# A change to a kernel

A Trainium2 kernel in raw Bass for eight cores. Each change is traced through the code before it is run; then its result is given, and at the end why.

## The inputs

From the reference program:

~~~python
D_MODEL = 1024
BATCH = 1
SEQ = 512
DEPTH = 1
DEC_BATCH = 8
DEC_SEQ = 1
PAST_LEN = 512
PAGE_SIZE = 128
HEAD_DIM = 64
HEADS_PER_GROUP = 4
DIL_GROUPS = ((128, 1), (512, 4), (2048, 16))
N_ATT_GROUPS = len(DIL_GROUPS)
ATT_WIDTH = N_ATT_GROUPS * HEADS_PER_GROUP * HEAD_DIM
ATT_OUT = HEADS_PER_GROUP * HEAD_DIM
QBLOCK = 128
POOL_WINDOWS = (2, 4, 8, 16)
N_POOL_GROUPS = len(POOL_WINDOWS)
POOL_WIDTH = D_MODEL // 2
POOL_GROUP = POOL_WIDTH // N_POOL_GROUPS
POOL_BUF = max(POOL_WINDOWS) - 1
SSM_WIDTH = D_MODEL // 2
SSM_GROUP_CH = 16
SSM_GROUPS = SSM_WIDTH // SSM_GROUP_CH
SSM_STATE = 64
N_BRANCH = 3
IN_COLS = 3 * ATT_WIDTH + POOL_WIDTH + SSM_WIDTH + N_BRANCH * D_MODEL
SPLIT_POINTS = (ATT_WIDTH, 2 * ATT_WIDTH, 3 * ATT_WIDTH,
                3 * ATT_WIDTH + POOL_WIDTH, 3 * ATT_WIDTH + POOL_WIDTH + SSM_WIDTH)
D_FF = ((8 * D_MODEL + 3 * 256 - 1) // (3 * 256)) * 256
ALPHA = (2 * DEPTH) ** 0.25
BETA = (8 * DEPTH) ** -0.25
LN_EPS = 1e-5
~~~

The reference program's inputs, by name, type and shape, before any split over the cores:

~~~text
x_prompt: float32 [1, 512, 1024]
x_sample: float32 [8, 1, 1024]
cache_k_w128: float32 [1, 8, 128, 4, 64]
cache_v_w128: float32 [1, 8, 128, 4, 64]
cache_k_w512: float32 [1, 8, 512, 4, 64]
cache_v_w512: float32 [1, 8, 512, 4, 64]
cache_k_w2048: float32 [1, 8, 512, 4, 64]
cache_v_w2048: float32 [1, 8, 512, 4, 64]
state_pool: float32 [1, 8, 15, 512]
state_ssm_re: float32 [1, 8, 32, 64]
state_ssm_im: float32 [1, 8, 32, 64]
w_in: float32 [1, 1024, 6400]
pool_w: float32 [1, 4, 128, 128]
pool_scale: float32 [1, 512]
ssm_lambda_re: float32 [1, 32, 64]
ssm_lambda_im: float32 [1, 32, 64]
ssm_b_re: float32 [1, 32, 64, 16]
ssm_b_im: float32 [1, 32, 64, 16]
ssm_c_re: float32 [1, 32, 16, 64]
ssm_c_im: float32 [1, 32, 16, 64]
ssm_d: float32 [1, 512]
ssm_log_step: float32 [1, 32]
ssm_w_glu: float32 [1, 512, 512]
w_br_att: float32 [1, 256, 1024]
w_br_pool: float32 [1, 512, 1024]
w_br_ssm: float32 [1, 512, 1024]
w_out: float32 [1, 1024, 1024]
ln1_g: float32 [1, 1024]
ln1_b: float32 [1, 1024]
ffn_w_gate: float32 [1, 1024, 2816]
ffn_w_up: float32 [1, 1024, 2816]
ffn_w_down: float32 [1, 2816, 1024]
ln2_g: float32 [1, 1024]
ln2_b: float32 [1, 1024]
~~~

## The kernel

This version passes the check below. Parts that the changes do not touch are left out, as marked.

~~~python
import math
from contextlib import ExitStack
import numpy as np
import concourse.bass as bass
from concourse import mybir
F32 = mybir.dt.float32
I32 = mybir.dt.int32
ALU = mybir.AluOpType
ACT = mybir.ActivationFunctionType
AX = mybir.AxisListType
P = 128
CORES = 8
D = 1024
SEQ, DEC = 512, 8
KD = D // P
FF = 2816
KF = FF // P
# ... lines 18 to 22 left out
PBUF = 15
MIX = 512
ATT = N_GROUPS * HEADS * E
COL_K, COL_V, COL_POOL, COL_SSM, COL_GATE = ATT, 2 * ATT, 3 * ATT, 3 * ATT + MIX, 3 * ATT + 2 * MIX
CH = 8
OWN = SEQ // CH
T = OWN + 1
# ... lines 30 to 39 left out
HALF_COLS, QUART = D // 2, D // 4
WIDE = HALF_COLS + QUART
PAIRS = 16
DKEYS = (P, P, PAST // DILATION[2])
DK = sum(DKEYS)
DCOLS = DK + N_GROUPS
# ... lines 46 to 70 stand in the diff
INDEX = {name: n for n, (name, _, _) in enumerate(GROUPS)}
BLOCKS_OF = {name: k * len(panels) for name, k, panels in GROUPS}
FIRST = {}
for _name, _, _ in GROUPS:
    FIRST[_name] = sum(BLOCKS_OF[n] for n in FIRST)
N_BLOCKS = sum(BLOCKS_OF.values())
# ... lines 77 to 86 stand in the diff
    if _name in ROWS:
        assert FIRST[_name] % CHUNK == 0 and BLOCKS_OF[_name] % CHUNK == 0
        for _c in range(FIRST[_name] // CHUNK, (FIRST[_name] + BLOCKS_OF[_name]) // CHUNK):
            TILED_CHUNK[_c] = len(TILED_CHUNK) + 1
# ... lines 91 to 97 stand in the diff
VEC = {}
for _name, _n in (("ln1_g", 8), ("ln1_b", 8), ("ln2_g", 8), ("ln2_b", 8), ("pool_scale", 4), ("ssm_d", 4), ("lam_re", 16),
                  ("lam_im", 16), ("log_step", 16), ("h0_re", 16), ("h0_im", 16), ("rfix", 8)):
# ... lines 101 to 113 stand in the diff
    for i in range(N_CHUNKS):
        if i in starts:
            free = list(range(n, n + starts[i])) + free
            n += starts[i]
        slots.append(free.pop(0))
        free.append(slots[-1])
    return slots
def build(nc, io):
    ctx = ExitStack()
    with ctx:
        place = [((nc.sbuf_base + 31) // 32) * 32]
        def region(size):
            where = place[0]
            place[0] += (size + 31) // 32 * 32
# ... lines 128 to 133 stand in the diff
                self.start, self.next, self.end = region(size), 0, size
            def at(self, name, shape, dt=F32):
                t = at(name, shape, dt, self.start + self.next)
                self.next += (4 * int(np.prod(shape[1:])) + 31) // 32 * 32
                assert self.next <= self.end, (name, self.next)
                return t
        class Over:
            def __init__(self, start, end):
                self.next, self.end = start, end
            def at(self, name, shape):
                t = at(name, shape, F32, self.next)
                self.next += (4 * int(np.prod(shape[1:])) + 31) // 32 * 32
                assert self.next <= self.end, (name, self.next)
                return t
        ring_slots = [at(f"ring{n}", [P, CHUNK * P]) for n in range(RING0)]
# ... lines 149 to 155 stand in the diff
        std_t = at("std_t", [P, 2])
        rstd = at("rstd", [P, 2])
        eye2 = at("eye2", [P, P])
# ... lines 159 to 162 left out
        yp = at("yp", [P, 4, T])
        gel = at("gel", [P, 4, T])
        gtmp = at("gtmp", [P, 4, T])
        ys = at("ys", [P, 4, T])
        ya = at("ya", [P, 2, T])
# ... lines 168 to 179 left out
        early = Area(46 * 1024)
# ... lines 181 to 191 left out
        bt = early.at("bt", [P, 2, 4, P])
# ... lines 193 to 202 left out
        spool = at("spool", [PBUF, MIX])
        sel = at("sel", [PBUF, 4, T])
        ident = at("ident", [P, P])
        q_t = at("q_t", [P, 6, T])
        att = Area(41 * 1024)
# ... lines 208 to 213 left out
        pt = att.at("pt", [P, 2, 6 * P])
        kc = att.at("kc", [P, 2, DCOLS])
        cv = att.at("cv", [P, 3, 2 * P])
        qbd = att.at("qbd", [P, N_GROUPS, 2, HEADS])
# ... lines 218 to 231 stand in the diff
        def sem(name):
# ... lines 233 to 249 stand in the diff
            engine.wait_ge(drained[slot_of(name)], INDEX[name] // 2 + 1)
        def bank(name, n=0):
            return ps[:, 2 * slot_of(name) + n, :]
        def narrow(name, panels, width=T, first=0):
            return bank(name)[:, first:first + panels * width].rearrange("p (o t) -> p o t", o=panels)
        def both_banks(name, width=WIDE):
            return ps[:, 2 * slot_of(name):2 * slot_of(name) + 2, :].rearrange("p b c -> p (b c)")[:, 0:width]
        slots = chunk_slots()
        users = {}
# ... lines 259 to 269 stand in the diff
            def weights(i):
                turn = users[slots[i]].index(i)
                if turn:
                    before = users[slots[i]][turn - 1]
# ... lines 274 to 282 stand in the diff
                    sp.wait_ge(sem("h_done"), 4)
                    for t, src in ((g2, "g2"), (b2, "b2")):
                        sp.dma_start(t[:, :], io[src]).then_inc(sem("gb_in"), 16)
                sp.dma_start(ring_slots[slots[i]][:, :], io["stream"][i]).then_inc(sem(f"chunk_in{slots[i]}"), 16)
            def stack(ct):
                wait_drained(sp, f"U{ct}")
                sp.dma_start(io["scratch"][ct], u_ssm[:, ct, :]).then_inc(sem(f"u_out{ct}"), 16)
            def unstack(ct):
                sp.wait_ge(sem(f"u_out{ct}"), 16)
                sp.wait_ge(sem("stack_zeros"), 1)
# ... lines 293 to 298 left out
            half = CHUNK * P // 2
            sp.dma_start(ring_slots[0][:, 0:half], io["stream"][0][:, 0:half]).then_inc(sem("first_in"), 16)
            sp.dma_start(x[:, 0:2, :], io["x"][:, 0:2, :]).then_inc(sem("x_in0"), 16)
            for n in range(1, 4):
                sp.dma_start(x[:, 2 * n:2 * n + 2, :], io["x"][:, 2 * n:2 * n + 2, :]).then_inc(sem(f"x_in{n}"), 16)
            sp.dma_start(ring_slots[0][:, half:], io["stream"][0][:, half:]).then_inc(sem("chunk_in0"), 16)
# ... lines 305 to 317 left out
            for n in range(3):
                sp.wait_ge(sem("y_done"), n + 1)
                if n == 0:
                    sp.dma_start(io["out_yd"], yout[QUAD - 1::QUAD, HALF_COLS:]).then_inc(sem("y_sent"), 16)
                else:
                    part = slice(QUART * (n - 1), QUART * n)
                    sp.dma_start(io["out_y"][:, part], yout[:, part]).then_inc(sem("y_sent"), 16)
            sp.wait_ge(sem("y_sent"), 48)
        @block.gpsimd
        def _(pool):
            count = [0]
            tt = nc.gpsimd.tensor_tensor
            def link(ins):
                count[0] += 1
                ins.then_inc(sem("pool_seq"), 1)
                pool.wait_ge(sem("pool_seq"), count[0])
# ... lines 334 to 338 left out
            ins.then_inc(sem("stack_zeros"), 1)
            for n in range(4):
                pool.wait_ge(sem(f"x_in{n}"), 16)
# ... lines 342 to 349 stand in the diff
            for h in range(HEADS):
                r = slice(64 * (h % 2), 64 * (h % 2) + 64)
                ins = nc.gpsimd.tensor_copy(qbd[r, :, h // 2, h:h + 1],
# ... lines 353 to 361 left out
            wait_drained(pool, "POOL")
# ... lines 363 to 369 left out
        def _(pe):
            mm = nc.tensor.matmul
            def tr(out, in_):
                n = in_.partition_size()
                return nc.tensor.transpose(out, in_, ident[0:n, 0:n])
            def moves(name, j, k):
                if name[0] == "U" or name[:2] in ("K0", "V0"):
                    return [(x[:, k, 0:SPLIT], bank(name)[:, 0:SPLIT]), (x[:, k, SPLIT:COLS], bank(name, 1)[:, 0:COLS - SPLIT])]
                if name in ("K1", "V1"):
                    return [(x[:, k, PARTNER0:COLS], bank(name)[:, W1 * j:W1 * j + W1])]
# ... lines 380 to 451 stand in the diff
                        q = 2 * (k // 4) + g
                        mm(bank(name)[QUAD * q:QUAD * q + QUAD, P * (k % 4):P * (k % 4) + P], src[:, k, QUAD * g:QUAD * g + QUAD], eye2[:, :],
                           start=k % 4 == 0, stop=False, skip_group_check=True)
                for k in range(KD):
# ... lines 456 to 471 stand in the diff
                    ins = tr(ps[:, 5, P * b:P * b + P], xh[:, HALF_COLS + P * b:HALF_COLS + P * b + P])
                ins.then_inc(sem("x_turned"), 1)
                pe.wait_ge(sem("xh_done"), 2)
                for b, c in ((0, 4), (1, 6)):
                    tr(ps[:, c, 0:P], xh[:, P * b:P * b + P]).then_inc(sem("x_turned"), 1)
                wait_drained(pe, "OUT")
# ... lines 478 to 491 stand in the diff
                for kind, groups in ((0, 2), (1, TILES)):
                    ins = mm(ps[:, 5, 256 + 32 * kind:256 + 32 * kind + 6 * groups], same[:, kind, :],
                             rstat[:, kind, 0:groups, :].rearrange("p j s -> p (j s)"), start=True, stop=True)
                ins.then_inc(sem("stat_spread"), 1)
# ... lines 496 to 504 left out
            def state_in(ct):
# ... lines 506 to 509 left out
                for q in range(4):
                    for n in range(2):
                        c = 2 * T * (q % 2) + T * n
                        for g in range(2):
                            r = slice(E * g, E * g + E)
                            ins = mm(ps[r, 4 + q // 2, c:c + T], bt[:, n, q, r], ust[ct][:, 2 * q + g, :], start=True, stop=True)
# ... lines 516 to 523 stand in the diff
                    for hc in range(2):
                        src = v0[:, hc, P * kt:P * kt + P] if kt < 4 else (v1[:, hc, 0:P] if kt == 4 else v2[:, hc, 0:OWN])
                        n = OWN if kt == 5 else P
# ... lines 527 to 529 left out
            def scores(hc):
                if hc == 0:
                    pe.wait_ge(sem("vtok_copied"), 1)
                    wait_drained(pe, "KV2")
                    wait_drained(pe, "Q")
# ... lines 535 to 542 left out
            def turn(hc):
# ... lines 544 to 600 left out
            def pool_map():
                pe.wait_ge(sem("pt_copied"), 2)
                wait_drained(pe, "POOL")
# ... lines 604 to 607 left out
            def keep_warm(n):
                pe.wait_ge(sem("ones_set"), 1)
                for _ in range(n):
                    mm(ps[:, 6, 0:4 * T], ones[:, :], x_own[:, 0, 0:4, :].rearrange("p g t -> p (g t)"), start=True, stop=True)
            def warm_up():
                pe.wait_ge(sem("ones_set"), 1)
                for _ in range(IDLE["start"]):
# ... lines 615 to 637 stand in the diff
                    todo[s[0]](*s[1:])
            stats(1)
        @block.scalar
        def _(act):
            A = nc.scalar.activation
            def load(dst, src, name):
                act.dma_start(dst, src).then_inc(sem(name), 16)
# ... lines 645 to 649 left out
            A(par[:, 7, :], par[:, 5, :], ACT.Sin).then_inc(sem("sin_done"), 1)
            load(bb[:, :, :, :], io["b"], "b_in")
            load(ident[:, :], io["ident"], "ident_in")
            def loads(n):
# ... lines 654 to 668 left out
            def drain(name):
                wait_group(act, name)
                done = drained[slot_of(name)]
                if name[0] == "U" or name[:2] in ("K0", "V0"):
                    dst, n = {"U": u_ssm, "K": k0, "V": v0}[name[0]], int(name[-1])
# ... lines 674 to 677 left out
                    ins.then_inc(done, 1)
                elif name in ("K1", "V1"):
                    A((k1 if name == "K1" else v1)[:, :, :], narrow(name, 2, W1), ACT.Copy).then_inc(done, 1)
                elif name == "KV2":
                    A(k2[:, :, :], narrow(name, 2), ACT.Copy)
                    A(v2[:, :, :], narrow(name, 2, T, 2 * T), ACT.Copy).then_inc(done, 1)
                elif name == "Q":
                    A(q_t[:, :, :], narrow(name, 6), ACT.Copy).then_inc(done, 1)
                elif name == "POOL":
                    both = ps[:, 2 * slot_of(name):2 * slot_of(name) + 2, 0:4 * T].rearrange("p b (g w) -> p b g w", g=2)
# ... lines 688 to 694 stand in the diff
                act.wait_ge(sem("bt_turned"), ct + 1)
                if ct:
                    for g in range(2):
                        act.wait_ge(sem(f"v_formed{g}"), ct)
                A(bt[:, :, :, :].rearrange("p n q s -> p n (q s)"), ps[:, 6:8, :], ACT.Copy).then_inc(sem("bt_copied"), 1)
            def v_copy(ct):
# ... lines 701 to 704 left out
                A(vsb[:, :, :].rearrange("p (b q) c -> p b (q c)", b=2), ps[:, 4:6, 0:4 * T], ACT.Copy).then_inc(sem("v_copied"), 1)
            def vtok_copy():
# ... lines 707 to 709 left out
                A(v_tok[0:OWN, 5, :], ps[0:OWN, 6, 2 * P:4 * P], ACT.Copy).then_inc(sem("vtok_copied"), 1)
            def exp(hc):
# ... lines 712 to 714 left out
            def turned(hc):
# ... lines 716 to 718 left out
                A(pt[0:OWN, hc, 5 * P:6 * P], ps[0:OWN, 5, P:2 * P], ACT.Copy).then_inc(sem("pt_copied"), 1)
            def decode_exp():
# ... lines 721 to 723 left out
            def decode_turned():
# ... lines 725 to 728 left out
                A(cv[32:32 + N_GROUPS, 2, :], ps[32:32 + N_GROUPS, 7, P:3 * P], ACT.Copy).then_inc(sem("dp_copied"), 1)
            def ya_copy():
                act.wait_ge(sem("pv_formed"), 2)
                A(ya[:, :, :], ps[:, 4, 0:2 * T].rearrange("p (o t) -> p o t", o=2), ACT.Copy).then_inc(sem("ya_done"), 1)
            def gelu():
                act.wait_ge(sem("gel_in"), 1)
                A(gtmp[:, :, :], gtmp[:, :, :], ACT.Tanh, scale=math.sqrt(2 / math.pi)).then_inc(sem("gel_tanh"), 1)
            def std(n):
# ... lines 737 to 746 stand in the diff
                    for h in range(2):
                        k = 4 * h + b
# ... lines 749 to 790 stand in the diff
            V = nc.vector
            count = [0]
            told = {}
            def link(ins):
                count[0] += 1
                ins.then_inc(sem("dve_seq"), 1)
                dve.wait_ge(sem("dve_seq"), count[0])
            def tell(ins, name):
                told[name] = told.get(name, 0) + 1
                ins.then_inc(sem(name), 1)
                dve.wait_ge(sem(name), told[name])
# ... lines 802 to 818 left out
            def unit_square():
                both = par[:, PR:PR + 2, :]
# ... lines 821 to 828 left out
            def params():
# ... lines 830 to 833 left out
                def exp(out, a):
# ... lines 835 to 917 left out
            def scan(ct):
# ... lines 919 to 924 left out
                both = vsb[:, :, :].rearrange("p q (n c) -> p n q c", n=2)
# ... lines 926 to 934 left out
            def scores(hc):
# ... lines 936 to 953 left out
            def gelu():
                dve.wait_ge(sem("y_formed"), TILES)
# ... lines 956 to 964 left out
                tell(V.scalar_tensor_tensor(gel[:, :, :], gtmp[:, :, :], 1.0, gel[:, :, :], ALU.add, ALU.mult), "gel_done")
            def pool_scale():
                dve.wait_ge(sem("pm_formed"), 1)
                s = vec[:, VEC["pool_scale"]].unsqueeze(2).broadcast_to([P, 4, T])
                V.tensor_tensor(yp[:, :, :], ps[:, 5, 0:4 * T].rearrange("p (o t) -> p o t", o=4), s, ALU.mult).then_inc(sem("yp_done"), 1)
            def glu():
# ... lines 971 to 1009 stand in the diff
                V.bn_stats(stat[:, 0, :], bank(name)[:, 0:HALF_COLS])
                link(V.bn_stats(stat[:, 1, :], bank(name, 1)[:, 0:QUART]))
                tell(V.tensor_tensor(rstat[:, :, :, :], stat[:, :, :].unsqueeze(2).broadcast_to([P, 2, TILES, 6]),
                                     mask[:, :, :].unsqueeze(3).broadcast_to([P, 2, TILES, 6]), ALU.mult), "stat_done")
# ... lines 1014 to 1019 left out
            def norm_first():
                moments(0, "OUT")
                inverse(0)
                for i, part in enumerate(PARTS):
                    kind = 1 if i == 0 else 0
                    ins = V.tensor_scalar(xh[:, part], both_banks("OUT")[:, part], mv[:, kind, 0:1], rstd[:, kind:kind + 1],
                                          ALU.subtract, ALU.mult)
                    if i < 2:
                        ins.then_inc(sem("xh_done"), 1)
                    else:
                        ins.then_inc(drained[slot_of("OUT")], 1)
                view, dst = decode_column("x_turned", ps[:, 5, 0:2 * P], x1_t)
                g, b = (vec[:, VEC[f"ln1_{c}"]].rearrange("p (q b) -> p q b", q=TILES) for c in "gb")
                link(V.tensor_tensor(dst, view, g, ALU.mult))
                tell(V.tensor_tensor(dst, dst, b, ALU.add), "x1_dve")
                for b, c in ((1, 6), (3, 5)):
                    dve.wait_ge(sem("x_turned"), b + 2)
                    for h in range(2):
                        k = 4 * h + b
                        g, s = (vec[:, VEC[f"ln1_{v}"]][:, k:k + 1] for v in "gb")
                        ins = V.tensor_scalar(x1_t[:, k, 0:OWN], ps[:, c, OWN * h:OWN * h + OWN], g, s, ALU.mult, ALU.add)
                    ins.then_inc(sem("x1_dve"), 1)
            def swiglu(i):
# ... lines 1043 to 1055 stand in the diff
                for i, part in enumerate(PARTS):
                    kind = 1 if i == 0 else 0
                    V.scalar_tensor_tensor(yout[:, part], both_banks("DN")[:, part], mv[:, kind, 0:1], g2[:, part], ALU.subtract, ALU.mult
# ... lines 1059 to 1065 left out
            def averages():
                def step(s):
# ... lines 1068 to 1088 left out
                ins.then_inc(sem("xbar_done"), 1)
# ... lines 1090 to 1102 left out
            scores(0)
            scores(1)
            normalise(0)
            normalise(1)
# ... lines 1107 to 1117 stand in the diff
            norm_last()
def core_constants(core):
    j = np.arange(OWN)
    key_j, key_s = np.empty(SEQ, np.int64), np.empty(SEQ, np.int64)
# ... lines 1122 to 1129 left out
        at = 0
# ... lines 1131 to 1141 left out
    sel = np.zeros((PBUF, 4, T), np.float32)
# ... lines 1143 to 1165 left out
def core_inputs(core, a):
    xs = np.zeros((SEQ, D), np.float32)
    first = CH - 1 - core
# ... lines 1169 to 1198 left out
    return {n: np.ascontiguousarray(v, dtype=np.float32) for n, v in out.items()}
def weight_stream(a):
    blocks = []
# ... lines 1202 to 1208 stand in the diff
    s = np.concatenate(blocks).reshape(N_CHUNKS, CHUNK, P, P)
    return np.ascontiguousarray(s.transpose(0, 2, 1, 3).reshape(N_CHUNKS, P, CHUNK * P))
def kernel(**inputs):
# ... lines 1212 to 1219 left out
        return np.stack([r.results[c][name] for c in range(CORES)])
# ... lines 1221 to 1224 left out
    ys = joined("out_yd")
# ... lines 1226 to 1240 left out
~~~

## The check

Each version is built for the chip and then run in the instruction-level simulator with its race detector on. The run must end, and the outputs must be finite and agree with the reference within bounds. A version can fail by a data race, a semaphore race, a deadlock, NaN or inf, wrong values, a read of memory that it has not written, or a refusal by the build. The simulator fills memory that was never written with NaN and refuses most reads of bytes that still belong to an earlier tile.

## Change 1, to the kernel above

~~~diff
--- before.py
+++ after.py
@@ -46,25 +46,25 @@
 TILES = 4
 QUAD = P // TILES
 KORDER = (0, 4, 1, 5, 2, 6, 3, 7)
-FFW = 512
-N_FF = -(-FF // FFW)
+N_FF = KF // 2
 def group_table():
     win = "w_in"
     out = [(f"U{c}", KD, [(win, COL_SSM + P * c)]) for c in range(4)]
-    out += [(f"K0{h}", KD, [(win, COL_K + P * h)]) for h in range(2)]
-    out += [(f"V0{h}", KD, [(win, COL_V + P * h)]) for h in range(2)]
-    out += [("K1", KD, [(win, COL_K + 256 + P * h) for h in range(2)]),
-            ("V1", KD, [(win, COL_V + 256 + P * h) for h in range(2)]),
-            ("KV2", KD, [(win, c + 512 + P * h) for c in (COL_K, COL_V) for h in range(2)]),
-            ("Q", KD, [(win, P * n) for n in range(6)]),
-            ("POOL", KD, [(win, COL_POOL + P * g) for g in range(4)])]
-    for b, name in ((0, "GA"), (1, "GP"), (2, "GS")):
-        out += [(name, KD, [(win, COL_GATE + D * b + P * o) for o in range(8)])]
-    for name, w, k in (("BP", "w_br_pool", 4), ("GLU", "ssm_w_glu", 4), ("BA", "w_br_att", 2), ("BS", "w_br_ssm", 4), ("OUT", "w_out", KD)):
-        out += [(name, k, [(w, P * o) for o in range(4 if name == "GLU" else 8)])]
-    for i in range(N_FF - 1):
-        out += [(f"FF{i}", KD, [(w, FFW * i + P * q) for q in range(4) for w in ("ffn_w_gate", "ffn_w_up")])]
-    out += [(f"FF{N_FF - 1}", KD, [(w, FFW * (N_FF - 1) + P * h) for h in range(2) for w in ("ffn_w_gate", "ffn_w_up")])]
+    one = {f"{n}0{h}": (KD, [(win, c + P * h)]) for n, c in (("K", COL_K), ("V", COL_V)) for h in range(2)}
+    one["K1"] = (KD, [(win, COL_K + 256 + P * h) for h in range(2)])
+    one["V1"] = (KD, [(win, COL_V + 256 + P * h) for h in range(2)])
+    one["KV2"] = (KD, [(win, c + 512 + P * h) for c in (COL_K, COL_V) for h in range(2)])
+    one["Q"] = (KD, [(win, P * n) for n in range(6)])
+    one["POOL"] = (KD, [(win, COL_POOL + P * g) for g in range(4)])
+    for b, name in enumerate(("GA", "GP", "GS")):
+        for h in range(2):
+            one[f"{name}{h}"] = (KD, [(win, COL_GATE + D * b + 512 * h + P * o) for o in range(4)])
+    out += [(name, *one[name]) for name in ("K00", "Q", "K01", "K1", "V1", "V00", "KV2", "V01", "POOL", "GA0", "GA1", "GP0", "GP1", "GS0", "GS1")]
+    for name, w, k in (("BP0", "w_br_pool", 4), ("BP1", "w_br_pool", 4), ("BA0", "w_br_att", 2), ("GLU", "ssm_w_glu", 4),
+                       ("BA1", "w_br_att", 2), ("BS0", "w_br_ssm", 4), ("BS1", "w_br_ssm", 4)):
+        out += [(name, k, [(w, (512 if name[-1] == "1" else 0) + P * o) for o in range(4)])]
+    out += [("OUT", KD, [("w_out", P * o) for o in range(8)])]
+    out += [(f"FF{i}", KD, [(w, P * (2 * i + o)) for w in ("ffn_w_gate", "ffn_w_up") for o in range(2)]) for i in range(N_FF)]
     out += [("DN", KF, [("ffn_w_down", P * o) for o in range(8)])]
     return out
 GROUPS = group_table()
@@ -77,10 +77,7 @@
 CHUNK = 16
 N_CHUNKS = N_BLOCKS // CHUNK
 assert N_BLOCKS % CHUNK == 0
-ROWS = {name: (k, len(panels)) for name, k, panels in GROUPS
-        if name in ("GA", "GP", "GS", "BP", "BS", "BA", "OUT", "DN") or name[:2] == "FF"}
-def k_order(name):
-    return KORDER if name == "OUT" or name[:2] == "FF" else tuple(range(ROWS[name][0]))
+ROWS = {name: (k, len(panels)) for name, k, panels in GROUPS if name in ("OUT", "DN")}
 PANELS, PANEL_OF_CHUNK, TILED_CHUNK, LAST_TILED = {}, {}, {}, {}
 for _name, _k, _panels in GROUPS:
     _before = max(PANELS.values(), default=0)
@@ -91,7 +88,7 @@
             LAST_TILED[_name] = TILED_CHUNK[_c]
         PANELS[_name] = _before
     else:
-        PANELS[_name] = _before + max(len(_panels), 1)
+        PANELS[_name] = _before + len(_panels)
         for _j in range(len(_panels)):
             for _b in range(_k):
                 PANEL_OF_CHUNK[(FIRST[_name] + _j * _k + _b) // CHUNK] = _before + _j + 1
@@ -101,13 +98,12 @@
     _at = sum(s.stop - s.start for s in VEC.values())
     VEC[_name] = slice(_at, _at + _n)
 N_VEC = sum(s.stop - s.start for s in VEC.values())
-IDLE = {"start": 6, "m": 4, "x1": 4}
-AFTER = {"K01": [("bt", 0)], "V00": [("v", 0)], "V01": [("bt", 1)], "K1": [("v", 1)], "V1": [("bt", 2)], "KV2": [("v", 2)],
-         "Q": [("bt", 3)], "POOL": [("v", 3), ("vtok",)]}
-INSIDE = {("GA", 2): [("scores", 0)], ("GA", 6): [("scores", 1)], ("GP", 1): [("turn", 0)], ("GP", 4): [("turn", 1), ("dscores",)],
-          ("GS", 0): [("dturn",)], ("GS", 1): [("y",)], ("GS", 3): [("pm",)], ("GS", 4): [("pv",)]}
+IDLE = {"start": 6, "x1": 4}
+AFTER = {"K00": [("bt", 0)], "Q": [("v", 0), ("bt", 1)], "K01": [("v", 1)], "K1": [("bt", 2)], "V1": [("v", 2)], "V00": [("bt", 3)],
+         "KV2": [("v", 3)], "V01": [("vtok",)], "POOL": [("scores", 0)], "GA0": [("scores", 1)], "GA1": [("turn", 0)],
+         "GP0": [("turn", 1), ("dscores",)], "GP1": [("y",)], "GS0": [("dturn",)], "GS1": [("pm",), ("pv",)]}
 RING0 = 7
-AREAS = {"u": (9, 1), "x": (13, 2), "early": (25, 5)}
+AREAS = {"u": (9, 1), "x": (18, 2), "early": (27, 5)}
 def chunk_slots():
     free, slots, n = list(range(RING0)), [], RING0
     starts = {first: count for first, count in AREAS.values()}
@@ -128,6 +124,7 @@
             return where
         def at(name, shape, dt=F32, offset=None):
             where = region(4 * int(np.prod(shape[1:]))) if offset is None else offset
+            print(name, where, 4*int(np.prod(shape[1:])))
             return nc.alloc_sbuf_tensor_at(name, shape, dt, offset=where)
         class Area:
             def __init__(self, size):
@@ -149,7 +146,7 @@
         vec = at("vec", [P, N_VEC])
         ones = at("ones", [P, P])
         small = at("small", [P, 32])
-        tg = at("tg", [P, 3, WIDE])
+        tg = at("tg", [P, 24, T])
         stat = at("stat", [P, 2, 6])
         rstat = at("rstat", [P, 2, TILES, 6])
         mv = at("mv", [P, 2, 2])
@@ -218,14 +215,15 @@
         vd = att.at("vd", [P, 2, N_GROUPS])
         ptd = att.at("ptd", [P, 3, HEADS])
         late = Over(att.start, att.start + att.end)
-        z, wide, m = (late.at(n, [P, WIDE]) for n in ("z", "wide", "m"))
-        m_t = late.at("m_t", [P, KD, T])
+        z = late.at("z", [P, KD, T])
+        m = late.at("m", [P, KD, T])
+        wide = late.at("wide", [P, 4, T])
         xh = late.at("xh", [P, WIDE])
         x1_t = late.at("x1_t", [P, KD, T])
         f_t = late.at("f_t", [P, KF, T])
+        ft, fa = (late.at(n, [P, 2, 2 * T]) for n in ("ft", "fa"))
         yout = late.at("yout", [P, WIDE])
-        again = Over(att.start, att.start + 3 * 4 * WIDE)
-        ft, fa, fo = (again.at(n, [P, 2, 3 * P]) for n in ("ft", "fa", "fo"))
+        print('used to',place[0],'of',nc.sbuf_usable_end,'early',early.start,early.start+early.next,early.start+early.end,'late',late.next,late.end)
         assert place[0] <= nc.sbuf_usable_end, place[0]
         ps = ctx.enter_context(nc.psum_tensor("ps", [P, 8, 512], F32))
         sems = {}
@@ -233,17 +231,20 @@
             if name not in sems:
                 sems[name] = ctx.enter_context(nc.semaphore(name))
             return sems[name]
-        panel_done = sem("panel_done")
+        panel_done = [sem("panel_done0"), sem("panel_done1")]
         drained = [sem("drained0"), sem("drained1")]
         tile_done = [sem(f"tile_done{q}") for q in range(TILES)]
         def wait_tiles(engine, n):
             for q in range(TILES):
                 engine.wait_ge(tile_done[q], n)
+        def wait_panels(engine, n):
+            for g in range(2):
+                engine.wait_ge(panel_done[g], n)
         def wait_group(engine, name):
             if name in ROWS:
                 wait_tiles(engine, LAST_TILED[name])
             else:
-                engine.wait_ge(panel_done, PANELS[name])
+                wait_panels(engine, PANELS[name])
         def slot_of(name):
             return INDEX[name] % 2
         def wait_drained(engine, name):
@@ -259,11 +260,6 @@
         for i, n in enumerate(slots):
             users.setdefault(n, []).append(i)
         own = x_own[:, :, 0, :]
-        def ff_part(name, up):
-            if name == f"FF{N_FF - 1}":
-                both = ps[:, 2 * slot_of(name):2 * slot_of(name) + 2, 0:2 * P]
-                return both[:, :, P * up:P * up + P]
-            return both_banks(name).rearrange("p (a s c) -> p a s c", a=3, s=2)[:, :, up, :]
         block = ctx.enter_context(nc.Block())
         @block.sync
         def _(sp):
@@ -274,9 +270,9 @@
                     if before in TILED_CHUNK:
                         wait_tiles(sp, TILED_CHUNK[before])
                     else:
-                        sp.wait_ge(panel_done, PANEL_OF_CHUNK[before])
+                        wait_panels(sp, PANEL_OF_CHUNK[before])
                 elif i == AREAS["x"][0]:
-                    sp.wait_ge(panel_done, PANELS["V1"])
+                    wait_group(sp, "V01")
                     sp.wait_ge(sem("xbar_done"), 1)
                     sp.wait_ge(sem("own_done"), 1)
                 elif i == AREAS["early"][0]:
@@ -342,8 +338,8 @@
             nc.gpsimd.tensor_copy(own, x[:, :, OWN0:COLS]).then_inc(sem("own_done"), 1)
             pool.wait_ge(sem("ident_in"), 16)
             nc.gpsimd.tensor_scalar(eye2[:, :], ident[:, :], 2.0 * ALPHA, None, ALU.mult).then_inc(sem("eye_done"), 1)
+            wait_drained(pool, "V01")
             wait_drained(pool, "KV2")
-            wait_drained(pool, "Q")
             for g, (k, v, c) in enumerate(((k0, v0, SEQ), (k1, v1, 2 * OWN), (k2, v2, OWN))):
                 nc.gpsimd.tensor_copy(kc[:, :, DK + g:DK + g + 1], k[:, :, c:c + 1])
                 link(nc.gpsimd.tensor_copy(vd[:, :, g:g + 1], v[:, :, c:c + 1]))
@@ -380,72 +376,67 @@
                 if name == "POOL":
                     out = bank(name, j // 2)[:, 2 * T * (j % 2):2 * T * (j % 2) + 2 * T]
                     return [(x_own[:, k, 0:j + 2:j + 1, :], out.rearrange("p (n t) -> p n t", n=2))]
-                col = gel[:, k, :] if name == "GLU" else own[:, k, :]
-                return [(col, bank(name)[:, T * j:T * j + T])]
+                src = {"GLU": gel, "BP": yp, "BS": ys, "BA": ya, "FF": x1_t}.get(name.rstrip("0123456789"), own)
+                return [(src[:, k, :], bank(name)[:, T * j:T * j + T])]
             def start_group(name):
                 n = INDEX[name]
                 if n >= 2:
                     pe.wait_ge(drained[n % 2], n // 2)
             def gemm(name, blocks, panels):
                 start_group(name)
+                def halves(out, w, col, first, last):
+                    return [mm(out[64 * g:64 * g + 64], w[:, 64 * g:64 * g + 64], col, start=first, stop=last, skip_group_check=name == "POOL")
+                            for g in range(2)]
                 for j in range(panels):
-                    for k in range(blocks):
+                    for i, k in enumerate(KORDER if name == "FF0" else range(blocks)):
                         b = FIRST[name] + j * blocks + k
-                        i = b // CHUNK
+                        c = b // CHUNK
                         if b == 0:
                             pe.wait_ge(sem("first_in"), 16)
                         elif b % CHUNK == 0 or b == CHUNK // 2:
-                            pe.wait_ge(sem(f"chunk_in{slots[i]}"), 16 * (users[slots[i]].index(i) + 1))
+                            pe.wait_ge(sem(f"chunk_in{slots[c]}"), 16 * (users[slots[c]].index(c) + 1))
                         if name == "U0" and k % 2 == 0:
                             pe.wait_ge(sem(f"x_in{k // 2}"), 16)
-                        w = ring_slots[slots[i]][:, P * (b % CHUNK):P * (b % CHUNK) + P]
+                        if name == "FF0" and j == 0 and i % 2 == 0:
+                            pe.wait_ge(sem("x1_dve"), 1)
+                            pe.wait_ge(sem(("x1_act", "x1_dve")[i // 2 % 2]), (1, 2, 2, 3)[i // 2])
+                        w = ring_slots[slots[c]][:, P * (b % CHUNK):P * (b % CHUNK) + P]
                         for col, out in moves(name, j, k):
-                            ins = mm(out, w, col, start=k == 0, stop=k == blocks - 1, skip_group_check=name == "POOL")
+                            done = halves(out, w, col, i == 0, i == blocks - 1)
+                        if i == blocks - 1 and name != "POOL":
+                            for g in range(2):
+                                done[g].then_inc(panel_done[g], 1)
                     if name == "POOL":
-                        ins = mm(moves(name, j, 0)[0][1][:, 1, :], spool[:, P * j:P * j + P], sel[:, j, :], start=False, stop=True,
-                                 skip_group_check=True)
-                    ins.then_inc(panel_done, 1)
+                        done = halves(moves(name, j, 0)[0][1][:, 1, :], spool[:, P * j:P * j + P], sel[:, j, :], False, True)
+                        for g in range(2):
+                            done[g].then_inc(panel_done[g], 1)
             def tiled(name):
                 start_group(name)
                 blocks, panels = ROWS[name]
-                n = P * panels
-                half = n // 2
+                half = P * panels // 2
                 dec = QUART
-                src = {"BP": yp, "BS": ys, "BA": ya, "OUT": m_t, "DN": f_t}.get(name, x1_t if name[:2] == "FF" else own)
-                seeded = name in ("OUT", "DN")
-                if seeded:
-                    pe.wait_ge(sem("eye_done"), 1)
-                    residual(name, own if name == "OUT" else x1_t)
-                order = k_order(name)
-                for i, k in enumerate(order):
-                    b = FIRST[name] + i * panels
+                src = {"OUT": m, "DN": f_t}[name]
+                pe.wait_ge(sem("eye_done"), 1)
+                residual(name, own if name == "OUT" else x1_t)
+                for k in range(blocks):
+                    b = FIRST[name] + k * panels
                     c = b // CHUNK
                     if b % CHUNK == 0:
                         pe.wait_ge(sem(f"chunk_in{slots[c]}"), 16 * (users[slots[c]].index(c) + 1))
-                    if name == "OUT" and i % 4 == 0:
-                        pe.wait_ge(sem("mt_act"), 1)
-                        pe.wait_ge(sem("mt_dve"), i // 4 + 1)
-                    if name == "FF0" and i % 2 == 0:
-                        pe.wait_ge(sem("x1_dve"), 1)
-                        pe.wait_ge(sem(("x1_act", "x1_dve")[i // 2 % 2]), (1, 2, 2, 3)[i // 2])
-                    if name == "DN" and k % 4 == 0:
-                        if k == 4 * (N_FF - 1):
-                            turn_f(N_FF - 1)
-                        pe.wait_ge(sem("ft_done"), k // 4 + 1)
-                    w = ring_slots[slots[c]][:, P * (b % CHUNK):P * (b % CHUNK) + n]
-                    first, last = i == 0 and not seeded, i == blocks - 1
+                    if name == "OUT" and k % 4 == 0:
+                        pe.wait_ge(sem("m_done"), k // 4 + 1)
+                    if name == "DN" and k % 2 == 0:
+                        wait_drained(pe, f"FF{k // 2}")
+                    w = ring_slots[slots[c]][:, P * (b % CHUNK):P * (b % CHUNK) + P * panels]
                     for q in range(TILES):
                         h, g = q // 2, q % 2
                         mm(bank(name)[QUAD * q:QUAD * q + QUAD, 0:half], src[:, k, QUAD * g:QUAD * g + QUAD], w[:, half * h:half * h + half],
-                           start=first, stop=last, skip_group_check=seeded)
+                           start=False, stop=k == blocks - 1, skip_group_check=True)
                     for q in range(TILES):
-                        at_ = half * (q // 2) if name == f"FF{N_FF - 1}" else dec * q
-                        ins = mm(bank(name, 1)[QUAD * q:QUAD * q + QUAD, 0:dec], src[:, k, T - QUAD:T], w[:, at_:at_ + dec],
-                                 start=first, stop=last, skip_group_check=seeded)
+                        ins = mm(bank(name, 1)[QUAD * q:QUAD * q + QUAD, 0:dec], src[:, k, T - QUAD:T], w[:, dec * q:dec * q + dec],
+                                 start=False, stop=k == blocks - 1, skip_group_check=True)
                         if (b + panels) % CHUNK == 0:
                             ins.then_inc(tile_done[q], 1)
-                    for s in INSIDE.get((name, i), []):
-                        todo[s[0]](*s[1:])
             def residual(name, src):
                 for k in range(KD):
                     for g in range(2):
@@ -456,16 +447,6 @@
                     q = k // 2
                     mm(bank(name, 1)[QUAD * q:QUAD * q + QUAD, P * (k % 2):P * (k % 2) + P], src[:, k, T - QUAD:T], eye2[:, :],
                        start=k % 2 == 0, stop=False, skip_group_check=True)
-            def turn_m():
-                pe.wait_ge(sem("m_done"), 1)
-                for b in range(2):
-                    ins = tr(ps[:, 5, P * b:P * b + P], m[:, HALF_COLS + P * b:HALF_COLS + P * b + P])
-                ins.then_inc(sem("m_turned"), 1)
-                for n, c in enumerate((4, 6)):
-                    pe.wait_ge(sem("m_done"), n + 2)
-                    for b in range(2):
-                        ins = tr(ps[:, c, P * b:P * b + P], m[:, 2 * P * n + P * b:2 * P * n + P * b + P])
-                    ins.then_inc(sem("m_turned"), 1)
             def turn_x():
                 pe.wait_ge(sem("xh_done"), 1)
                 for b in range(2):
@@ -478,14 +459,6 @@
                 tr(ps[:, 7, 0:P], xh[:, 2 * P:3 * P]).then_inc(sem("x_turned"), 1)
                 pe.wait_ge(sem("x1_dve"), 1)
                 tr(ps[:, 5, 0:P], xh[:, 3 * P:4 * P]).then_inc(sem("x_turned"), 1)
-            def turn_f(i):
-                wait_drained(pe, f"FF{i}")
-                if i >= 2:
-                    pe.wait_ge(sem("ft_done"), i - 1)
-                c = 6 + i % 2
-                for b in range(3 if i < N_FF - 1 else 2):
-                    ins = tr(ps[:, c, P * b:P * b + P], fo[:, i % 2, P * b:P * b + P])
-                ins.then_inc(sem("f_turned"), 1)
             def stats(n):
                 pe.wait_ge(sem("same_in"), 32)
                 pe.wait_ge(sem("stat_done"), n + 1)
@@ -516,8 +489,8 @@
                             if q == 3 and n == 1:
                                 ins.then_inc(sem(f"v_formed{g}"), 1)
             def vtok():
-                wait_drained(pe, "V1")
                 wait_drained(pe, "KV2")
+                wait_drained(pe, "V01")
                 pe.wait_ge(sem("v_copied"), 4)
                 pe.wait_ge(sem("bt_copied"), 4)
                 for kt in range(6):
@@ -615,23 +588,18 @@
                     mm(ps[:, 6, 0:P], ones[:, :], ones[:, :], start=True, stop=True)
             todo = {"bt": turn_b, "v": state_in, "vtok": vtok, "scores": scores, "turn": turn, "dscores": decode_scores,
                     "dturn": decode_turn, "y": ssm_out, "pv": att_out, "pm": pool_map}
-            needs = {"KV2": [("own_done", 1)], "POOL": [("xbar_done", 1), ("const_in", 32)], "BP": [("yp_done", 1)], "GLU": [("gel_done", 1)],
-                     "BA": [("ya_done", 1)], "BS": [("ys_done", 1)]}
+            needs = {"KV2": [("own_done", 1)], "POOL": [("xbar_done", 1), ("const_in", 32)], "BP0": [("yp_done", 1)],
+                     "BA0": [("ya_done", 1)], "GLU": [("gel_done", 1)], "BS0": [("ys_done", 1)]}
             warm_up()
             for name, blocks, panels in GROUPS:
                 for s, v in needs.get(name, []):
                     pe.wait_ge(sem(s), v)
+                if name == "FF0":
+                    stats(0)
+                    keep_warm(IDLE["x1"])
+                    turn_x()
                 if name in ROWS:
-                    if name == "FF0":
-                        stats(0)
-                        keep_warm(IDLE["x1"])
-                        turn_x()
                     tiled(name)
-                    if name == "BS":
-                        keep_warm(IDLE["m"])
-                        turn_m()
-                    if name[:2] == "FF" and name != "FF0":
-                        turn_f(int(name[2:]) - 1)
                 else:
                     gemm(name, blocks, len(panels))
                 for s in AFTER.get(name, []):
@@ -688,7 +656,8 @@
                     A(upool[:, :, :].rearrange("p (b g) t -> p b g t", g=2), both[:, :, :, 0:T], ACT.Copy)
                     A(diff[:, :, :].rearrange("p (b g) t -> p b g t", g=2), both[:, :, :, T:2 * T], ACT.Copy).then_inc(done, 1)
                 elif name[0] == "G" and name != "GLU":
-                    A(tg[:, "APS".index(name[1]), :], both_banks(name), ACT.Tanh, scale=0.5).then_inc(done, 1)
+                    n = 8 * "APS".index(name[1]) + 4 * int(name[-1])
+                    A(tg[:, n:n + 4, :], narrow(name, 4), ACT.Tanh, scale=0.5).then_inc(done, 1)
                 elif name == "GLU":
                     A(gtmp[:, :, :], narrow(name, 4), ACT.Tanh, scale=0.25).then_inc(done, 1)
             def bt_copy(ct):
@@ -737,10 +706,6 @@
                 A(small[:, 16:17], small[:, 0:1], ACT.Sqrt)
                 act.wait_ge(sem("var_done"), n + 1)
                 A(std_t[:, :], mv[:, :, 1], ACT.Sqrt, bias=small[:, 0:1]).then_inc(sem("std_done"), 1)
-            def m_copy():
-                act.wait_ge(sem("m_turned"), 2)
-                A(m_t[:, :, 0:OWN].rearrange("p (h b) t -> p b h t", h=2)[:, 0:2],
-                  ps[:, 4, 0:2 * P].rearrange("p (b h t) -> p b h t", b=2, h=2), ACT.Copy).then_inc(sem("mt_act"), 1)
             def x1_copy():
                 for b, c in ((0, 4), (2, 7)):
                     act.wait_ge(sem("x_turned"), b + 2)
@@ -749,42 +714,21 @@
                         g, s = (vec[:, VEC[f"ln1_{v}"]][:, k:k + 1] for v in "gb")
                         ins = A(x1_t[:, k, 0:OWN], ps[:, c, OWN * h:OWN * h + OWN], ACT.Identity, bias=s, scale=g)
                     ins.then_inc(sem("x1_act"), 1)
-            def f_tanh(i):
-                name = f"FF{i}"
-                wait_group(act, name)
-                if i >= 2:
-                    wait_drained(act, f"FF{i - 2}")
-                src = ff_part(name, 0)
-                dst = ft[:, i % 2, 0:src.shape[1] * P].rearrange("p (a c) -> p a c", c=P)
-                A(dst, src, ACT.Tanh, scale=0.5).then_inc(sem("f_tanh"), 1)
-            def f_copy(i):
-                act.wait_ge(sem("f_turned"), i + 1)
-                c = 6 + i % 2
-                if i < N_FF - 1:
-                    A(f_t[:, 4 * i:4 * i + 4, 0:OWN].rearrange("p (h b) t -> p b h t", h=2),
-                      ps[:, c, 0:2 * P].rearrange("p (b h t) -> p b h t", b=2, h=2), ACT.Copy)
-                    A(f_t[:, 4 * i:4 * i + 4, OWN:T], ps[:, c, 2 * P:3 * P].rearrange("p (q r) -> p q r", q=TILES)[:, :, QUAD - 1:QUAD],
-                      ACT.Copy).then_inc(sem("ft_done"), 1)
-                else:
-                    A(f_t[:, 4 * i:4 * i + 2, 0:OWN], ps[:, c, 0:P].rearrange("p (h t) -> p h t", h=2), ACT.Copy)
-                    A(f_t[:, 4 * i:4 * i + 2, OWN:T], ps[:, c, P:2 * P].rearrange("p (h r) -> p h r", h=2)[:, :, QUAD - 1:QUAD],
-                      ACT.Copy).then_inc(sem("ft_done"), 1)
-            for step in ("U0", (loads, 0), "U1", (loads, 1), "U2", (loads, 2), "U3", (loads, 3), "K00", "K01", (bt_copy, 0), "V00", (v_copy, 0), "V01", (bt_copy, 1),
-                         "K1", (v_copy, 1), "V1", (bt_copy, 2), "KV2", (v_copy, 2), "Q", (bt_copy, 3), "POOL", (v_copy, 3),
-                         (vtok_copy,), (exp, 0), (exp, 1), "GA", (turned, 0), (turned, 1), (decode_exp,), "GP",
-                         (decode_turned,), (gelu,), (ya_copy,), "GS", "GLU"):
+            for step in ("U0", (loads, 0), "U1", (loads, 1), "U2", (loads, 2), "U3", (loads, 3), "K00", (bt_copy, 0), "Q", (v_copy, 0),
+                         (bt_copy, 1), "K01", (v_copy, 1), "K1", (bt_copy, 2), "V1", (v_copy, 2), "V00", (bt_copy, 3), "KV2", (v_copy, 3),
+                         "V01", (vtok_copy,), "POOL", (exp, 0), "GA0", (exp, 1), "GA1", (turned, 0), "GP0", (turned, 1), (decode_exp,),
+                         "GP1", (gelu,), "GS0", (decode_turned,), "GS1", (ya_copy,), "GLU"):
                 if isinstance(step, str):
                     drain(step)
                 else:
                     step[0](*step[1:])
-            m_copy()
             std(0)
             x1_copy()
             for i in range(N_FF):
-                f_tanh(i)
-                if i:
-                    f_copy(i - 1)
-            f_copy(N_FF - 1)
+                wait_group(act, f"FF{i}")
+                if i >= 2:
+                    wait_drained(act, f"FF{i - 2}")
+                A(ft[:, i % 2, :], bank(f"FF{i}")[:, 0:2 * T], ACT.Tanh, scale=0.5).then_inc(sem("f_tanh"), 1)
             std(1)
         @block.vector
         def _(dve):
@@ -971,39 +915,26 @@
                 wait_drained(dve, "GLU")
                 tell(V.scalar_tensor_tensor(ys[:, :, :], gtmp[:, :, :], 1.0, gel[:, :, :], ALU.add, ALU.mult), "ys_done")
             def branch(name):
+                h = int(name[-1])
                 wait_group(dve, name)
-                n = "APS".index(name[1])
-                wait_drained(dve, ("GA", "GP", "GS")[n])
-                done = drained[slot_of(name)]
-                if name == "BP":
+                wait_drained(dve, f"G{name[1:]}")
+                n = 8 * "APS".index(name[1]) + 4 * h
+                gate, out, done = tg[:, n:n + 4, :], slice(4 * h, 4 * h + 4), drained[slot_of(name)]
+                if name == "BP0":
                     dve.wait_ge(sem("pv_formed"), 2)
                     dve.wait_ge(sem("kv_sent"), 16 * 6)
-                    V.scalar_tensor_tensor(z[:, :], tg[:, n, :], 1.0, both_banks(name), ALU.add, ALU.mult).then_inc(done, 1)
-                    wait_drained(dve, name)
-                if name == "BA":
-                    V.scalar_tensor_tensor(wide[:, :], tg[:, n, :], 1.0, both_banks(name), ALU.add, ALU.mult).then_inc(done, 1)
-                    wait_drained(dve, name)
-                    link(V.tensor_tensor(z[:, :], wide[:, :], z[:, :], ALU.add))
-                if name == "BS":
-                    for i, part in enumerate(PARTS):
-                        ins = V.scalar_tensor_tensor(wide[:, part], tg[:, n, part], 1.0, both_banks(name)[:, part], ALU.add, ALU.mult)
-                        if i < 2:
-                            link(ins)
-                        else:
-                            ins.then_inc(done, 1)
-                            wait_drained(dve, name)
-                        tell(V.scalar_tensor_tensor(m[:, part], wide[:, part], 0.25, z[:, part], ALU.mult, ALU.add), "m_done")
+                dst = z[:, out, :] if name[1] == "P" else wide[:, :, :]
+                V.scalar_tensor_tensor(dst, gate, 1.0, narrow(name, 4), ALU.add, ALU.mult).then_inc(done, 1)
+                wait_drained(dve, name)
+                if name[1] == "A":
+                    link(V.tensor_tensor(z[:, out, :], wide[:, :, :], z[:, out, :], ALU.add))
+                if name[1] == "S":
+                    tell(V.scalar_tensor_tensor(m[:, out, :], wide[:, :, :], 0.25, z[:, out, :], ALU.mult, ALU.add), "m_done")
             PARTS = (slice(HALF_COLS, WIDE), slice(0, QUART), slice(QUART, HALF_COLS))
             def decode_column(ready, src, dst):
                 dve.wait_ge(sem(ready), 1)
                 view = src.rearrange("p (b q r) -> p q b r", b=2, q=TILES)[:, :, :, QUAD - 1]
                 return view, dst[:, :, T - 1].rearrange("p (q b) -> p q b", q=TILES)
-            def m_copy():
-                view, dst = decode_column("m_turned", ps[:, 5, 0:2 * P], m_t)
-                V.tensor_copy(dst, view).then_inc(sem("mt_dve"), 1)
-                dve.wait_ge(sem("m_turned"), 3)
-                V.tensor_copy(m_t[:, :, 0:OWN].rearrange("p (h b) t -> p b h t", h=2)[:, 2:4],
-                              ps[:, 6, 0:2 * P].rearrange("p (b h t) -> p b h t", b=2, h=2)).then_inc(sem("mt_dve"), 1)
             def moments(n, name):
                 dve.wait_ge(sem("same_in"), 32)
                 wait_group(dve, name)
@@ -1043,13 +974,9 @@
                 name = f"FF{i}"
                 dve.wait_ge(sem("f_tanh"), i + 1)
                 wait_group(dve, name)
-                gate, up = ff_part(name, 0), ff_part(name, 1)
-                a = gate.shape[1]
-                t_, s_, o_ = (t[:, i % 2, 0:a * P].rearrange("p (a c) -> p a c", c=P) for t in (ft, fa, fo))
-                link(V.scalar_tensor_tensor(s_, t_, 1.0, gate, ALU.add, ALU.mult))
-                if i >= 2:
-                    dve.wait_ge(sem("f_turned"), i - 1)
-                V.tensor_tensor(o_, s_, up, ALU.mult).then_inc(drained[slot_of(name)], 1)
+                link(V.scalar_tensor_tensor(fa[:, i % 2, :], ft[:, i % 2, :], 1.0, bank(name)[:, 0:2 * T], ALU.add, ALU.mult))
+                V.tensor_tensor(f_t[:, 2 * i:2 * i + 2, :], fa[:, i % 2, :].rearrange("p (o t) -> p o t", o=2), narrow(name, 2, T, 2 * T),
+                                ALU.mult).then_inc(drained[slot_of(name)], 1)
             def norm_last():
                 moments(1, "DN")
                 dve.wait_ge(sem("gb_in"), 32)
@@ -1107,11 +1034,13 @@
             decode()
             gelu()
             pool_scale()
-            branch("BP")
+            branch("BP0")
+            branch("BP1")
+            branch("BA0")
             glu()
-            branch("BA")
-            branch("BS")
-            m_copy()
+            branch("BA1")
+            branch("BS0")
+            branch("BS1")
             norm_first()
             for i in range(N_FF):
                 swiglu(i)
@@ -1202,7 +1131,7 @@
     for name, k, panels in GROUPS:
         if name in ROWS:
             by_panel = [a[w][0][:, c:c + P].reshape(k, 1, P, P) for w, c in panels]
-            blocks.append(np.concatenate(by_panel, axis=1)[list(k_order(name))].reshape(-1, P, P))
+            blocks.append(np.concatenate(by_panel, axis=1).reshape(-1, P, P))
         else:
             for w, c in panels:
                 blocks.append(a[w][0][:, c:c + P].reshape(k, P, P))
~~~

### Trace

**Step 1. Hunks.**
- Group table: token-major FFW groups go. `N_FF` becomes 11. Order is U0-3, K00, Q, K01, K1, V1, V00, KV2, V01, POOL, GA0..GS1, BP0, BP1, BA0, GLU, BA1, BS0, BS1, OUT, FF0-10, DN.
- `ROWS`: only OUT and DN. `k_order` goes.
- `AFTER` replaces `INSIDE`; chunk areas become x at 18, early at 27.
- Prints; `tg` is [P,24,T]; `late` layout is new (`z`, `m`, `wide`, `ft`, `fa`).
- `panel_done` becomes two semaphores, with `wait_panels`; `ff_part` goes.
- SP: chunk 18 waits for V01. Pool: V01 and KV2 waits replace KV2 and Q.
- PE: `gemm` splits each block into two 64-column halves; `tiled` only seeded; `turn_m`, `turn_f` go; `vtok` waits and the `needs` table change.
- ACT: gate drains per half, new step order, `m_copy`, `f_tanh`, `f_copy` go. DVE: `branch`, `swiglu` and call order change.
- `weight_stream`: no k permutation.

**Step 2. Block counts.** U ends at block 32, K00 40, Q 88, K01 96, K1 112, V1 128, V00 136, KV2 168, V01 176, POOL 208, gates 400. BP ends at 432, BA0 440, GLU 456, BA1 464, BS 496, OUT 560, FF 912, DN 1088. OUT starts at chunk 31 and DN at chunk 57, both whole; the assert holds and there are 68 chunks. GLU crosses block 448 at j=2, k=0, where `b % CHUNK == 0` makes the wait. OUT supplies `tile_done` 1..4 and DN 5..15, matching `LAST_TILED`.

**Step 3. Do the split halves count correctly?** `done[g].then_inc(panel_done[g], 1)` fires once per panel and per half. A U group writes two banks and `done` holds the second bank's pair; the Trainium skill on TensorE says matmuls complete in program order. Both halves are awaited by `wait_panels`. Halves g=0 and g=1 cover quadrants 0-1 and 2-3, and the zero region is bank by quadrant, so the start flags do not clear each other. A later panel's start clears bits only after the earlier panel has finished. POOL adds the `sel` product before panel j+1 starts. Closed.

**Step 4. Drained counts.** INDEX: Q 5, KV2 10, V01 11, POOL 12, GLU 22, OUT 26, FF0 27, DN 38. GLU waits `drained[0]` >= 11 (BP1) before starting and drains to 12; BS0 waits for 12. ACT and DVE increments on one slot are thereby ordered through PE. DN waits for 19 on slot 0, which is FF9's value, and `wait_drained(pe, f"FF{k // 2}")` at k=0, 10, 20 names FF0, FF5, FF10, the writers of `f_t[:, k]` and `f_t[:, k+1]`.

**Step 5. FF operands.** ACT reads `bank[:, 0:130]`; DVE reads gate at 0:130 and up at 130:260. Each DVE instruction has one PSUM tensor input. `ft[i % 2]` is protected by `wait_drained(act, f"FF{i - 2}")`, and `fa` by the `f_tanh` wait that follows it. FF0 in KORDER: i=0, 2, 4, 6 wait for `x1_act` 1, `x1_dve` 2, `x1_act` 2, `x1_dve` 3, matching columns (0,4), (1,5), (2,6), (3,7). The weight address uses k, and the stream is natural order. Consistent.

**Step 6. Branches and m.** `branch("BP0")` reads `tg[:, 8:12]`, written by the GP0 drain with n=8; BS1 reads `tg[:, 20:24]`, GS1's. The arithmetic on z, wide and m is the old one, transposed. `m_done` reaches 1 after BS0 and 2 after BS1; OUT asks `k // 4 + 1`. The late buffers sum to 21,280 bytes in a 41,984-byte area; `tg` shrinks.

**Step 7. Moved side work.** Order y before dturn: ACT runs GP1, gelu, GS0, decode_turned, GS1, ya_copy; PE runs GP1, y, GS0, dturn, GS1, pm, pv. GS1 needs GP1 drained, which precedes gelu on ACT. gelu needs `gel_in`, which needs y, already issued. No printed cycle. The inner waits of `ssm_out` and `decode_turn` are left out.

`vtok` waits for V01 (drained1 >= 6) and KV2 (drained0 >= 6), covering V00 (9) and V1 (8). Pool's same two waits cover Q (5) as well. SP's chunk 18 waits for V01, the last group reading `x` in the new order.

**Step 8. Who writes what Q reads?** `moves("Q", ...)` falls through to `src = {...}.get(name.rstrip("0123456789"), own)`, so Q streams `own[:, k, :]`, that is `x_own[:, :, 0, :]`. Its writer is Pool: `nc.gpsimd.tensor_copy(own, x[:, :, OWN0:COLS]).then_inc(sem("own_done"), 1)`.

The PE waits are in `needs`: `"KV2": [("own_done", 1)]`, and no entry for Q. In the old order KV2 (index 10) came before Q (11), so KV2's wait covered Q. Now Q is index 5 and KV2 index 10: the first Q matmul is issued after K00 and `("bt", 0)`, five groups before the wait.

**Step 9. Does anything else order it?** U0 waits for `x_in0..3`, which are the SP loads Pool also waits for, not Pool's copy. `start_group("Q")` waits `drained[1]` >= 2, from ACT's U3 drain, which reads PSUM. Q's blocks 40..87 lie in chunks 2 to 5, fresh ring slots; SP waits `own_done` only at chunk 18. `warm_up` waits `ones_set`. `turn_b(0)` is between K00 and Q, and its lines are left out, as are those of the DVE before it; its printed role is transposing B parameters, with no visible connection to `own`. `state_in` comes after Q. So the printed code has no edge from Pool's write to Q's read.

**Step 10. What form does it take?** Pool's copy needs only the x loads, while PE still has the U groups and K00 ahead of Q. The copy has therefore probably landed in time, giving right values rather than NaN. Memory access is nevertheless unordered, Pool write against PE read on SBUF, and the detector looks for exactly that.

**Step 11. Forecast.** Counts, banks and the new FF path hold. The one fault is that moving Q ahead of KV2 leaves it without the `own_done` wait. A detector report of a data race on `x_own` is expected at Q. The remaining doubt is an unseen wait inside `turn_b` that could order Pool's copy indirectly.

Verdict before the run: it fails with a data race (chance of passing: 10 in 100).

### Result

The version failed with a data race.

~~~text
RaceCondition: Single-core race (core 0)
READ(x_own_80) without proper synchronization with prior op WRITE(x_own_80) which is Pool instruction #12, but this READ is only synchronized with Pool instructions through #7.
Prior Instruction I-405 :  PL TensorCopy wait:S[x_in3]>=16 out=[dt.float32@x_own_80_set:[[2600, 128], [325, 8], [1, 65]]] in=[dt.float32@x_79_set+448:[[4104, 128], [513, 8], [1, 65]]]  update:S[own_done]++1
Current Instruction I-630 :  PE Matmult wait:S[drained1]>=2 out=[dt.float32@ps_set+1024:[[4096, 64], [1, 65]]] in=[dt.float32@x_own_80_set:[[2600, 128], [1, 65]], dt.float32@ring2_51_set+1024:[[2048, 128], [1, 64]]] start_tensor_calc=True stop_tensor_calc=False tile_size=(128, 64) tile_position=(0, 0) 
~~~

## Trying a fix

Steps 8 and 9 found this fault. I-405 is Pool instruction #12, the copy into `own` that raises `own_done`; I-630 is a Q matmul whose wait is `drained1` at 2, ordered only after Pool #7. Q, now `own`'s first reader, has to carry the wait that `needs` gives KV2.

~~~diff
--- before.py
+++ after.py
@@ -589,5 +589,5 @@
             todo = {"bt": turn_b, "v": state_in, "vtok": vtok, "scores": scores, "turn": turn, "dscores": decode_scores,
                     "dturn": decode_turn, "y": ssm_out, "pv": att_out, "pm": pool_map}
-            needs = {"KV2": [("own_done", 1)], "POOL": [("xbar_done", 1), ("const_in", 32)], "BP0": [("yp_done", 1)],
+            needs = {"Q": [("own_done", 1)], "POOL": [("xbar_done", 1), ("const_in", 32)], "BP0": [("yp_done", 1)],
                      "BA0": [("ya_done", 1)], "GLU": [("gel_done", 1)], "BS0": [("ys_done", 1)]}
             warm_up()
~~~

PE waits for `own_done` before Q's first matmul, and that wait also covers the later reads of `own` by KV2 and the gates on the same engine. Pool's copy needs only the x loads, so no cycle arises, and no count or space total changes. The risk is a second fault that the first one hid, in the moved attention and SSM steps, whose inner waits and banks are left out. The printed counts hold, so a pass is more likely than not. Chance of passing: 66 in 100.

The patched version passed the check.

The run confirms that the moved entry closes the race, and the check found no second fault behind it; the patched version was not run on a chip. It cures the fault: Q now waits for Pool's copy, which gives up only the unordered start. Adding a Q entry beside KV2's would serve equally. That Pool's copy "needs only the x loads" rests partly on left-out Pool lines; the pass shows no deadlock.

## Why change 1 failed

The rule is that a read needs an order after the write it depends on when the two run on different engines. It comes from the message and from the Trainium skill's overview, which states that engines run independently and that unsynced access to the same memory is a real hazard.

In the kernel before the change, KV2 (index 10) preceded Q (index 11) on PE, so KV2's wait covered Q through program order. A chip could read old bytes in the failing version if Pool lags; that timing is not run.

The trace in hindsight. Step 8 decided it and Step 9 ruled out the other printed edges. Their recount holds: Q at index 5, blocks 40 to 87 and a start wait of `drained[1]` >= 2.

Step 9 rested partly on left-out lines of `turn_b`. The message settles that doubt, since it shows no order from Pool's copy to Q's read. Step 10's remark that the copy has "probably landed" is a guess about timing, not run. Step 7 left the inner waits of `ssm_out` and `decode_turn` open; the patched version passes with that order unchanged, so the simulator found no deadlock there.

To carry over. When groups on one engine's queue are reordered, list each wait attached to a group by name and check that every reader that relied on it still comes after it or is ordered after the write in some other way; here Q overtook KV2, which held the `own_done` wait.
